# A change to a kernel

A Trainium2 kernel in Tile. Each change is traced through the code before it is run; then its result is given, and at the end why.

## The inputs

From the reference program:

~~~python
D_MODEL = 1024
BATCH = 1
SEQ = 512
DEPTH = 2
GRID_W = 64
CTX_LEN = 256
HEAD_DIM = 64
ROPE_THETA = 10000.0
Q_BLOCK = 128
EPS = 1e-6
B_WIDTH = D_MODEL // 4
B_GROUPS = 4
B_GROUP_DIM = B_WIDTH // B_GROUPS
POOL_WINDOWS = (2, 4, 8, 16)
A_WIDTH = D_MODEL - B_WIDTH
A_Q_HEADS = A_WIDTH // HEAD_DIM
A_KV_HEADS = A_Q_HEADS // 3
A_GROUP = A_Q_HEADS // A_KV_HEADS
A_KV_WIDTH = A_KV_HEADS * HEAD_DIM
A_IN_WIDTH = A_WIDTH + 2 * A_KV_WIDTH + B_WIDTH
D_CH = D_MODEL // 4
C_QK_DIM = HEAD_DIM
C_V_DIM = 2 * HEAD_DIM
C_WIDTH = D_MODEL - D_CH
C_HEADS = C_WIDTH // C_V_DIM
CONV_WIDTH = 31
C_IN_WIDTH = 3 * C_WIDTH + 2 * D_CH
FFN_HIDDEN = -(-8 * D_MODEL // (3 * 256)) * 256
ALPHA = (2.0 * DEPTH) ** 0.25
BETA = (8.0 * DEPTH) ** -0.25
F32 = jnp.float32
RET_HEADS = 4
RET_HEAD_DIM = D_MODEL // 2 // RET_HEADS
RET_VALUE_DIM = D_MODEL // 2 // RET_HEADS
RET_CHUNK = 128
RET_WIDTH = RET_HEADS * RET_VALUE_DIM
WIN_Q_HEADS = 8
WIN_KV_HEADS = 2
WINDOW = 128
N_GROUPS = 4
def setup_inputs(seed=0):
    out = dict(first_inputs(seed))
    for name, value in second_inputs(seed + 1).items():
        if name != "x":
            out[name + "_2"] = value
    return out
def setup_inputs(seed=0):
    import zlib
    import numpy as np
    out = dict(_drawn_inputs(seed))
    spreads = {}
    factors = {'ctx': 2.786,
     'ab_q_gain': 8.0,
     'ab_k_gain': 8.0,
     'ab_pool_scale': 7.62,
     'cd_lambda_q1': 3.876,
     'cd_lambda_k1': 8.0,
     'cd_lambda_q2': 8.0,
     'cd_lambda_k2': 8.0,
     'cd_subln_gain': 6.868,
     'cd_conv_b': 8.0,
     'cd_conv_ln_g': 8.0,
     'cd_conv_ln_b': 25.54,
     'ada_b': 3.278,
     'ret_gn_gain_2': 7.971,
     'sink_logit_2': 21.692,
     'router_coarse_b_2': 20.701,
     'router_fine_b_2': 7.745}
    for name, (base, spread) in spreads.items():
        noise = np.random.default_rng([zlib.crc32(name.encode()), seed]).standard_normal(out[name].shape)
        drawn = base * np.exp(spread * noise) if base else spread * noise
        out[name] = jnp.asarray(drawn.astype(out[name].dtype))
    for name, factor in factors.items():
        out[name] = (out[name] * factor).astype(out[name].dtype)
    return out
~~~

## The kernel

This version passes the check below. Parts that the changes do not touch are left out, as marked.

~~~python
import math
from contextlib import ExitStack
import numpy as np
import concourse.bass as bass
import concourse.tile as tile
from concourse import mybir
from concourse.bass import ds
from concourse._compat import with_exitstack
F32 = mybir.dt.float32
F32R = mybir.dt.float32r
BF16 = mybir.dt.bfloat16
I32 = mybir.dt.int32
AF = mybir.ActivationFunctionType
ALU = mybir.AluOpType
AX = mybir.AxisListType
PSUM = bass.MemoryType.PSUM
P = 128
D = 1024
KB = D // P
N_LAT, N_CTX = 512, 256
N_ALL = N_LAT + N_CTX
ALPHA = (2.0 * 2) ** 0.25
# ... lines 23 to 62 left out
        for n, t0, tiles in ((N_CTX, 0, 2), (N_LAT, 2, 4)):
# ... lines 64 to 93 left out
    def at(self, part, k, c0, n, nk=1):
# ... lines 95 to 102 left out
class Kern:
    PAGES, PAIRS = 29, 4
    def __init__(self, ctx, tc, I, out, dbg):
        self.ctx, self.tc, self.nc, self.I, self.out, self.dbg = ctx, tc, tc.nc, I, out, dbg or {}
        e = ctx.enter_context
        self.per = e(tc.tile_pool(reuse_waits="tile", name="per", bufs=1))
        self.rawp = e(tc.tile_pool(reuse_waits="tile", name="rawp", bufs=4))
        self.small = e(tc.tile_pool(reuse_waits="tile", name="small", bufs=4))
        self.half = e(tc.tile_pool(reuse_waits="tile", name="half", bufs=3))
        self.ring = e(tc.tile_pool(reuse_waits="tile", name="ring", bufs=self.PAIRS))
        self.arena = e(tc.tile_pool(reuse_waits="tile", name="arena", bufs=self.PAGES))
        self.ps = e(tc.tile_pool(reuse_waits="tile", name="ps", bufs=4, space=PSUM))
    def pt(self, name, shape, dt=F32):
        return self.per.tile(shape, dt, name=name, tag=name, bufs=1)
    def sm(self, shape, name, dt=F32, bufs=4):
        return self.small.tile(shape, dt, name=name, tag=name, bufs=bufs)
    def pg(self, shape, dt, name):
        return self.arena.tile(shape, dt, name=name, tag="pg")
    def hp(self, shape, name, dt=F32, ring="ha"):
        return self.half.tile(shape, dt, name=name, tag=ring, bufs=2 if ring == "ha" else 3)
    def rg(self, shape, dt, name, r):
        return self.ring.tile(shape, dt, name=name, tag=f"r{r}")
    def b1(self, name="b1"):
        return self.ps.tile([P, 512], F32, name=name, tag="b1", bufs=4)
    def b2(self, name="b2"):
        return self.ps.tile([P, 1024], F32, name=name, tag="b2", bufs=2)
    def raw(self, src, a, b, eng=None):
        t = self.rawp.tile([P, 2048], F32, name="raw", tag="raw")
        v = t[:, :a * b].rearrange("p (a b) -> p a b", a=a)
        (eng or self.nc.sync).dma_start(v, src)
        return v
    def bc_row(self, row_ap, n, name, scale=None):
# ... lines 135 to 147 left out
    def split(self, src, shape, name="w"):
        nc = self.nc
        hi, lo = self.rg(shape, F32R, name + "h", 0), self.rg(shape, F32R, name + "l", 1)
        nc.scalar.activation(hi, src, AF.Copy)
        nc.vector.tensor_sub(lo, src, hi.bitcast(F32))
        return hi, lo
# ... lines 154 to 158 left out
    def mm3(self, out, ah, al, bh, bl, start, stop):
        mm = self.nc.tensor.matmul
        mm(out, ah, bh, start=start, stop=False)
        mm(out, ah, bl, start=False, stop=False)
        mm(out, al, bh, start=False, stop=stop)
    def evac_hilo(self, hi, lo, ps, scale=None):
# ... lines 165 to 171 left out
    def put_cat(self, cat, k0, nk, c0, ps, scale=None):
# ... lines 173 to 181 left out
        nc, I = self.nc, self.I
# ... lines 183 to 187 left out
        self.ident = self.sq[:, 0, :]
# ... lines 189 to 192 left out
        ps = self.b1()
# ... lines 194 to 199 left out
        nc, I = self.nc, self.I
# ... lines 201 to 213 left out
        ps = self.b1()
# ... lines 215 to 229 left out
        nc, I = self.nc, self.I
# ... lines 231 to 257 left out
    def mod_cols(self, l, which, lc, lnkey, name):
# ... lines 259 to 266 left out
        else:
            lg = self.col(lnkey[0], lnkey[2]).rearrange("p (q j) -> p q j", q=2)
# ... lines 269 to 293 left out
        nc.scalar.activation(z, x, AF.Identity, bias=sd[:, 2:3], scale=sd[:, 1:2])
# ... lines 295 to 329 left out
    def proj_tile(self, parts, X, t0, n, name="pj"):
        ps = self.b1(name)
# ... lines 332 to 356 left out
    def ffn(self, l, X, tiles, first, x, g2, pre, tail):
        nc, I = self.nc, self.I
# ... lines 359 to 365 left out
        def gemm1(pr):
# ... lines 367 to 371 left out
            for c0, n in chunks:
                for j in range(2):
                    if j not in W:
                        W[j] = (self.split(rg[:, :, j * P:(j + 1) * P], [P, KB, P]),
                                self.split(ra[:, :, j * P:(j + 1) * P], [P, KB, P]))
                    if c0 >= N_CTX and H[1][j] is None:
                        H[1][j] = self.pg([P, 2, 512], F32R, "hl")
                    ps = self.b2("ag")
                    for o, (wh, wl) in ((512, W[j][0]), (0, W[j][1])):
                        for k in range(KB):
                            self.mm3(ps[:, o:o + n], wh[:, k, :], wl[:, k, :], X.at(0, k, c0, n), X.at(1, k, c0, n),
                                     k == 0, k == KB - 1)
# ... lines 384 to 387 left out
                    nc.scalar.activation(hh, sg[:, :n], AF.Copy)
                    nc.vector.tensor_sub(hpart(H, j, 1, c0, n), sg[:, :n], hh.bitcast(F32))
            return H
        def gemm2(pr, H, tail):
            rw = self.raw(w_out[pr * 256:(pr + 1) * 256, :].rearrange("(j p) f -> p j f", p=P), 2, D)
            wp = [self.split(rw[:, j, :].rearrange("p (a f) -> p a f", a=2), [P, 2, 512]) for j in range(2)]
            if pr == npair - 1:
                pre()
            for t in tiles:
                for o in range(2):
                    ps = self.b1("y")
                    for j in range(2):
                        self.mm3(ps, hpart(H, j, 0, t * P, P), hpart(H, j, 1, t * P, P), wp[j][0][:, o, :], wp[j][1][:, o, :],
# ... lines 401 to 416 left out
    def rope_pair(self, x, C, S, m, w):
        nc = self.nc
        g, h = x.shape[1], x.shape[2]
# ... lines 420 to 423 left out
        for a in range(m):
            for s in range(2):
                nc.gpsimd.tensor_mul(ov[:, :, :, a, s, :], xv[:, :, :, a, 1 - s, :],
                                     sv[:, :, a, s, :].unsqueeze(2).to_broadcast([P, g, h, w]))
        nc.vector.tensor_mul(t1, x, C.unsqueeze(2).to_broadcast([P, g, h, 2 * m * w]))
        nc.vector.tensor_add(x, t1, t2)
    def rms_heads(self, x, d, eng=None):
        nc = self.nc
        g = x.shape[1]
# ... lines 433 to 437 left out
        ss = self.sm([P, 2, 16], "ss")
        nc.vector.reduce_sum(ss[:, 0, :g], sq, axis=AX.X)
        nc.scalar.activation(ss[:, 0, :g], ss[:, 0, :g], AF.Sqrt, bias=self.eps[:, 0:1], scale=1.0 / d)
        nc.vector.reciprocal(ss[:, 1, :g], ss[:, 0, :g])
        nc.vector.tensor_mul(x, x, ss[:, 1, :g].unsqueeze(2).to_broadcast([P, g, d]))
    def flip(self, dst, srcs, eng):
        nc = self.nc
        ps = self.b1("fl")
        n = len(srcs) * P
        for j, s in enumerate(srcs):
            nc.tensor.transpose(ps[:, j * P:(j + 1) * P], s.bitcast(F32), self.ident)
        if eng == 0:
            nc.scalar.activation(dst, ps[:, :n], AF.Copy)
        else:
            nc.vector.tensor_copy(dst, ps[:, :n])
    def flip_rows(self, pr, s_n, PT, c0):
        nc = self.nc
        for a in range(0, s_n, 4):
            b = min(s_n, a + 4)
            tp = self.b1("pt")
            for s in range(a, b):
                nc.tensor.transpose(tp[:, (s - a) * P:(s - a + 1) * P], pr[:, s * P:(s + 1) * P], self.ident)
            src = tp[:, :(b - a) * P].rearrange("p (s q) -> p s q", q=P)
            if a == 0:
                nc.scalar.activation(PT[:, a:b, c0:c0 + P], src, AF.Copy)
            else:
                nc.vector.tensor_copy(PT[:, a:b, c0:c0 + P], src)
    def soft_exp(self, ps, n, scale):
        nc = self.nc
        nm = self.sm([P, 4], "nm")
        nc.vector.tensor_reduce(nm[:, 0:1], ps[:, :n], axis=AX.X, op=ALU.max, negate=True)
        if scale != 1.0:
            nc.vector.tensor_scalar(nm[:, 1:2], nm[:, 0:1], scale, None, op0=ALU.mult)
        b = nm[:, 1:2] if scale != 1.0 else nm[:, 0:1]
        pr = self.rg([P, 768], F32, "pr", 0)
        nc.scalar.activation(pr[:, :n], ps[:, :n], AF.Exp, bias=b, scale=scale, accum_out=nm[:, 2:3])
        nc.vector.reciprocal(nm[:, 3:4], nm[:, 2:3])
        return pr, nm
    def x_load(self, ts, src):
        self.x = {t: self.pg([P, D], F32, f"x{t}") for t in ts}
# ... lines 478 to 483 left out
        I = self.I
        return I["ctx"][0, t * P:(t + 1) * P, :] if t < 2 else I["x"][0, (t - 2) * P:(t - 1) * P, :]
    def start0(self):
        nc, tc = self.nc, self.tc
        steps = self.ada_start(0)
        x0 = [self.pg([P, D], F32, "x0") for t in range(6)]
        for t in range(6):
            nc.scalar.dma_start(x0[t], self.x_src(t))
        lat = [self.pg([P, 2, 512], F32, "xr") for _ in range(4)]
        cx = [self.pg([P, 4, 256], F32, "xr") for _ in range(2)]
        for t in range(6):
            for h in range(2):
                ps = self.b1("tr")
                for j in range(4):
                    k = 4 * h + j
                    nc.tensor.transpose(ps[:, j * P:(j + 1) * P], x0[t][:, k * P:(k + 1) * P], self.ident)
                if t < 2:
                    nc.scalar.activation(cx[h][:, :, t * P:(t + 1) * P], ps.rearrange("p (k f) -> p k f", k=4), AF.Copy)
                else:
                    for i in range(2):
                        nc.scalar.activation(lat[2 * h + i][:, :, (t - 2) * P:(t - 1) * P],
                                             ps[:, 256 * i:256 * i + 256].rearrange("p (k f) -> p k f", k=2), AF.Copy)
# ... lines 506 to 508 left out
        X = XT(self)
        for lc in (1, 0):
            G, B = GB[lc]
            c0, n = (0, 256) if lc else (256, 512)
            for k in range(KB):
                v = cx[k // 4][:, k % 4, :] if lc else lat[k // 2][:, k % 2, :]
                h = X.at(0, k, c0, n)
                nc.scalar.activation(h, v, AF.Identity, bias=B[:, k:k + 1], scale=G[:, k:k + 1])
                nc.vector.tensor_scalar(v, v, G[:, k:k + 1], B[:, k:k + 1], op0=ALU.mult, op1=ALU.add)
                nc.vector.tensor_sub(X.at(1, k, c0, n), v, h.bitcast(F32))
        return X, steps[8:]
    def layer0(self, X, extra):
        nc, I = self.nc, self.I
        extra = list(extra)
        RL = [self.pg([P, 4, 4, 64], F32, "RL") for _ in range(4)]
# ... lines 524 to 530 stand in the diff
        nc.gpsimd.tensor_scalar(gq, gq, 0.125, None, op0=ALU.mult)
        tab = self.pg([P, 2, 2, 4, 64], F32, "tab")
        for i, g in enumerate((gq, gk)):
            nc.gpsimd.tensor_mul(tab[:, i, 0], rope[:, :, 0:64], g.unsqueeze(1).to_broadcast([P, 4, 64]))
            for a in range(2):
                for s in range(2):
                    o = 32 * a + 16 * s
                    q = 32 * a + 16 * (1 - s)
                    nc.gpsimd.tensor_mul(tab[:, i, 1, :, o:o + 16], rope[:, :, 64 + o:80 + o],
                                         g[:, q:q + 16].unsqueeze(1).to_broadcast([P, 4, 16]))
        vu = [self.pg([P, 2, 512], F32, "vu") for _ in range(3)]
        def norm_rot(o):
            r = RC[o]
            self.rms_heads(r.rearrange("p t h d -> p (t h) d"), 64)
            for h0, nh, g in ((0, 8, gq),) if o == 0 else ((0, 4, gq), (4, 4, gk)):
                nc.vector.tensor_mul(r[:, :, h0:h0 + nh, :], r[:, :, h0:h0 + nh, :],
                                     g.unsqueeze(1).unsqueeze(1).to_broadcast([P, 2, nh, 64]))
# ... lines 548 to 550 left out
        def sink(o):
            def f(t, ps):
                if o == 2:
                    nc.scalar.activation(vu[t // 2][:, t % 2, :], ps, AF.Copy)
                    return
                if t < 2:
                    nc.scalar.activation(RC[o][:, t], ps.rearrange("p (h d) -> p h d", d=64), AF.Copy)
                    return
                for i in range(2):
                    nc.scalar.activation(RL[2 * o + i][:, t - 2], ps[:, 256 * i:256 * i + 256].rearrange("p (h d) -> p h d", d=64), AF.Copy)
# ... lines 561 to 574 left out
        for t0, nt in ((0, 2), (2, 4)):
# ... lines 576 to 580 left out
            for b in range(2):
                ps = self.b1("pool")
# ... lines 583 to 591 left out
                nc.scalar.activation(pl[:, :n], ps[:, :n], AF.Copy)
                ps = self.b1("mix")
                nc.tensor.matmul(ps[:, :n], wpool[:, b, :], pl[:, :n], start=True, stop=True)
                self.evac_hilo(cat.at(0, 6 + b, t0 * P, n), cat.at(1, 6 + b, t0 * P, n), ps[:, :n], scale=self.vs[:, b:b + 1])
        def halves(h):
            return (slice(0, 2), RC[h // 8][:, :, h % 8, :]), (slice(2, 6), RL[h // 4][:, :, h % 4, :])
        def flip_k(kv):
            kT = []
            ks = [self.rg([P, 6, 2, 64], F32R, "ks", 1) for _ in range(2)]
            for ts, r in halves(12 + kv):
                rk = r.unsqueeze(2).to_broadcast([P, ts.stop - ts.start, 2, 64])
                nc.scalar.activation(ks[0][:, ts], rk, AF.Copy)
# ... lines 604 to 610 left out
        def flip_q(h):
            qs = self.rg([P, 6, 2, 64], F32R, "qs", 1)
            for ts, r in halves(h):
                nc.scalar.activation(qs[:, ts, 0, :], r, AF.Copy)
# ... lines 615 to 619 left out
        def weigh(hp, t):
            n = (2 if t < 2 else 6) * P
            out = []
            for h in (2 * hp, 2 * hp + 1):
                ps = self.b2("sc")
# ... lines 625 to 633 left out
        def attend(hp, t, rows):
# ... lines 635 to 639 left out
            ps = self.b1("o")
# ... lines 641 to 649 left out
        for hp in range(6):
            for t in range(6):
                rows = weigh(hp, t)
                for _ in range(min(2, len(extra))):
                    extra.pop(0)()
# ... lines 655 to 663 left out
        while extra:
            extra.pop(0)()
# ... lines 666 to 671 left out
    def residual(self, tiles, gain, bias):
        gb, bb = self.bc_row(gain, D, "lng", ALPHA), self.bc_row(bias, D, "lnb", ALPHA)
        for t in tiles:
            self.affine(self.nc.gpsimd, self.x[t], self.x[t], gb, bb)
    def first(self):
        nc, I = self.nc, self.I
        X, steps = self.start0()
        tiles = range(6)
# ... lines 680 to 686 left out
        X = XT(self)
# ... lines 688 to 694 left out
        def pre():
# ... lines 696 to 704 left out
        self.ffn(0, X, tiles, ((0, N_CTX), (N_CTX, N_LAT)), x, [g2[c] for c in lc], pre, tail)
# ... lines 706 to 711 left out
        X = XT(self)
# ... lines 713 to 728 left out
    def layer1(self, X):
        nc, I = self.nc, self.I
# ... lines 731 to 740 left out
        def put_heads(dst, t, ps, scale=1.0):
# ... lines 742 to 789 left out
        def s_u(t, ps):
# ... lines 791 to 793 left out
            tp = self.b1("zt")
# ... lines 795 to 879 left out
        nc, I = self.nc, self.I
# ... lines 881 to 928 left out
    def decay(self):
        nc, I = self.nc, self.I
        a = I["ret_decay_logit_2"]
        x = self.sm([P, 8], "dlx", bufs=1)
        nc.gpsimd.dma_start(x, bass.AP(tensor=a.tensor, offset=a.offset, ap=[[0, P], [1, 8]]))
# ... lines 934 to 936 left out
        nc.scalar.activation(y, w, AF.Exp, scale=-1.0)
# ... lines 938 to 947 left out
        lg = self.sm([P, 8], "dlg", bufs=1)
# ... lines 949 to 962 left out
    def even(self, X):
        nc, I = self.nc, self.I
# ... lines 965 to 976 left out
        sl = I["sink_logit_2"]
        nc.gpsimd.dma_start(sink, bass.AP(tensor=sl.tensor, offset=sl.offset, ap=[[0, P], [1, 8]]))
# ... lines 979 to 982 left out
        def s_qb(t, ps):
            for i in range(2):
                nc.scalar.activation(QB[i][:, t - 2], ps[:, 256 * i:256 * i + 256].rearrange("p (h d) -> p h d", d=64), AF.Copy,
                                     scale=0.125)
                if t == 5:
                    self.rope_pair(QB[i], rope[1][:, :, 0:64], rope[1][:, :, 64:128], 1, 32)
        def s_a(dst, scale):
            def f(t, ps):
# ... lines 991 to 995 left out
                tp = self.b1("tr")
# ... lines 997 to 1032 left out
        def window(t, qT, kT):
# ... lines 1034 to 1038 left out
            for h in range(8):
# ... lines 1040 to 1052 left out
                nc.vector.reduce_max(nm[:, 0, h:h + 1], ps[:, :n], axis=AX.X)
# ... lines 1054 to 1060 left out
            for pair in range(4):
                PT = self.pg([P, 2, 3, P], F32, "wPT")
                for i in range(2):
                    h = 2 * pair + i
                    nc.vector.tensor_scalar(prs[h], prs[h], nm[:, 4, h:h + 1], None, op0=ALU.mult)
                    tp = self.b1("wt")
                    for s in range(nb):
                        nc.tensor.transpose(tp[:, s * P:(s + 1) * P], prs[h][:, s * P:(s + 1) * P], self.ident)
                    if i:
                        nc.vector.tensor_copy(PT[:, i, :nb, :], tp[:, :n].rearrange("p (s q) -> p s q", q=P))
                    else:
                        nc.scalar.activation(PT[:, i, :nb, :], tp[:, :n].rearrange("p (s q) -> p s q", q=P), AF.Copy)
                ps = self.b1("wo")
# ... lines 1074 to 1081 left out
        kaT = [self.pg([P, 2, 512], F32, "kaT") for _ in range(2)]
# ... lines 1083 to 1090 left out
        va = [self.pg([P, 2, 512], F32, "va") for _ in range(2)]
        self.proj(w_in, 1024, 512, X, lat, s_v)
        gng = self.bc_row(I["ret_gn_gain_2"][0:1], 512, "gng")
        ga = [self.pg([P, 2, 512], F32, "ga") for _ in range(2)]
        self.proj(w_in, 1536, 512, X, lat, s_g)
        Y = [self.pg([P, 2, 4, P], F32, "Y") for _ in range(2)]
        for h in range(4):
            AT = [self.pg([P, 2, 512], F32, "AT") for _ in range(2)]
            for jb in range(4):
                ps = self.b1("rs")
                nc.tensor.matmul(ps, kaT[h // 2][:, h % 2, jb * P:(jb + 1) * P], qaT[h // 2][:, h % 2, :], start=True, stop=True)
                nc.vector.tensor_mul(AT[jb // 2][:, jb % 2, :], ps, E[h][:, 384 - P * jb:896 - P * jb])
            ps = self.b1("ry")
# ... lines 1104 to 1107 left out
            mv = self.sm([P, 4, 2], "gmv")
            for t in range(4):
                st = self.sm([P, 6], "gst")
                nc.vector.bn_stats(st, ps[:, t * P:(t + 1) * P])
                nc.vector.bn_aggr(mv[:, t, :], st)
            sd = self.sm([P, 2, 4], "gsd")
# ... lines 1114 to 1118 left out
        for t in range(4):
            y = Y[t // 2][:, t % 2]
            nc.vector.tensor_mul(y, y, ga[t // 2][:, t % 2, :].rearrange("p (h d) -> p h d", d=P))
            tp = self.b1("yt")
            for h in range(4):
                nc.tensor.transpose(tp[:, h * P:(h + 1) * P], y[:, h, :], self.ident)
            self.put_cat(cat, 0, 4, N_CTX + t * P, tp.rearrange("p (h d) -> p h d", d=P))
        return cat
    def dft_consts(self):
        I = self.I
        u = self.raw(I["c_dft_s"].rearrange("(k p) f -> p k f", p=P), 4, 512)
        s = [self.split_pg(u[:, 2 * i:2 * i + 2, :], [P, 2, 512], "dft") for i in range(2)]
        u = self.raw(I["c_dft_d"].rearrange("(k p) f -> p k f", p=P), 2, 512)
        return s, self.split_pg(u, [P, 2, 512], "dft")
    def fourier(self, xs, consts):
        nc = self.nc
        cs_, (dh, dl) = consts
        G, B = self.col("ln2_gain_2", 0), self.sm([P, 2, KB], "dc", bufs=1)
        nc.vector.tensor_scalar(B[:, 0], self.col("ln2_bias_2", 0), math.sqrt(512.0), None, op0=ALU.mult)
        X = XT(self)
        for g in range(4):
            ah, al = self.pg([P, 2, 512], F32R, "ah"), self.pg([P, 2, 512], F32R, "al")
            for b in range(2):
                f0 = (2 * g + b) * P
                ps = self.b1("f1")
                for t in range(4):
                    sh, sl = cs_[t // 2]
                    self.mm3(ps, xs[t][0][:, f0:f0 + P], xs[t][1][:, f0:f0 + P], sh[:, t % 2, :], sl[:, t % 2, :], t == 0, t == 3)
# ... lines 1147 to 1149 left out
                nc.vector.tensor_scalar(v, ps[:, 0:1], G[:, k:k + 1], B[:, 0, k:k + 1], op0=ALU.mult, op1=ALU.add)
                nc.scalar.activation(h0, v, AF.Copy)
                nc.vector.tensor_sub(al[:, b, 0:1], v, h0.bitcast(F32))
            for b in range(2):
                k = 2 * g + b
                cs, sn = slice(b * P, (b + 1) * P), slice(256 + b * P, 256 + (b + 1) * P)
                pq = self.b2("f2")
                for j in range(2):
                    self.mm3(pq[:, 0:258], dh[:, j, cs], dl[:, j, cs], ah[:, j, 0:258], al[:, j, 0:258], j == 0, j == 1)
                for j in range(2):
                    self.mm3(pq[:, 512:768], dh[:, j, sn], dl[:, j, sn], ah[:, j, 256:512], al[:, j, 256:512], j == 0, j == 1)
                q = self.hp([P, 256], "fq")
                nc.scalar.activation(q, pq[:, 512:768], AF.Copy)
# ... lines 1163 to 1167 left out
                nc.scalar.activation(h, y, AF.Copy)
                nc.gpsimd.tensor_sub(X.at(1, k, N_CTX, N_LAT), y, h.bitcast(F32))
        return X
    def moe_consts(self):
        nc = self.nc
        def io(name, shape, pattern, base, cm, dt=F32):
            t = self.pt(name, shape, dt)
            nc.gpsimd.iota(t, pattern=pattern, base=base, channel_multiplier=cm, allow_small_or_imprecise_dtypes=True)
# ... lines 1176 to 1179 left out
        self.pidx = io("pidx", [P, 1], [[0, 1]], 0, 1)
        self.tm = io("tm", [P, 4, 32], [[1, 4], [0, 32]], -32, 0)
        self.trib = self.pt("trib", [P, 2, P], BF16)
        nc.vector.tensor_copy(self.trib[:, 0, :], self.sq[:, 1, :])
        nc.vector.memset(self.trib[:, 1, :], 1.0)
    def mix_out(self, l, w, cat):
        I, x, nc = self.I, self.x, self.nc
        self.xTf = [self.pg([P, 2, 512], F32, "xTf") for _ in range(4)]
        self.xg = self.tc.dram_tile([N_LAT, D], F32, name=f"xg{l}")
        G, B = self.col("ln1_gain_2", l), self.col("ln1_bias_2", l)
        gb = self.bc_row(I["ln1_gain_2"][l:l + 1], D, "lng")
        bb = self.bc_row(I["ln1_bias_2"][l:l + 1], D, "lnb")
        wr = self.pg([P, KB + 1, 36], F32, "wr")
        nc.scalar.dma_start(wr[:, 0:KB, 0:4], I["router_coarse_w_2"][l].rearrange("(k p) e -> p k e", p=P))
        nc.scalar.dma_start(wr[:, 0:KB, 4:36], I["router_fine_w_2"][l].rearrange("(k p) e -> p k e", p=P))
        for nm, c0, n in (("router_coarse_b_2", 0, 4), ("router_fine_b_2", 4, 32)):
            a = I[nm][l:l + 1]
# ... lines 1197 to 1202 stand in the diff
                ps = self.b1("tr")
                for j in range(4):
                    nc.tensor.transpose(ps[:, j * P:(j + 1) * P], z[:, (4 * h + j) * P:(4 * h + j + 1) * P], self.ident)
                for j in range(4):
                    k = 4 * h + j
                    dst, src = self.xTf[k // 2][:, k % 2, (t - 2) * P:(t - 1) * P], ps[:, j * P:(j + 1) * P]
                    if h:
# ... lines 1210 to 1231 stand in the diff
        def sc(i, n):
            return scr[:, i, :4 * n].rearrange("p (t e) -> p t e", t=4)
        L, FM, oh0, oh1, M, T2 = (sc(i, 36 if i == 0 else 32) for i in range(6))
        C, F = L[:, :, 0:4], L[:, :, 4:36]
        def b4(a, n):
            return a.unsqueeze(2).to_broadcast([P, 4, n])
        def first_max(oh, src, m, n, w):
            nc.vector.reduce_max(m, src, axis=AX.X)
            nc.vector.tensor_tensor(oh, src, b4(m, n), op=ALU.is_equal)
            nc.vector.tensor_mul(oh, oh, w.unsqueeze(1).to_broadcast([P, 4, n]))
            v = self.sm([P, 4], "fm")
            nc.vector.reduce_max(v, oh, axis=AX.X)
            nc.vector.tensor_tensor(oh, oh, b4(v, n), op=ALU.is_equal)
        ohg, cm, ec = tl([P, 4, 4], "ohg"), tl([P, 4], "cm"), tl([P, 4, 4], "ec")
        first_max(ohg, C, cm, 4, self.wt[:, 0:4])
        pen = tl([P, 4, 4], "pen")
        nc.vector.tensor_scalar(pen, ohg, -1.0, 1.0e30, op0=ALU.add, op1=ALU.mult)
        F4, M4 = F.rearrange("p t (g e) -> p t g e", g=4), FM.rearrange("p t (g e) -> p t g e", g=4)
        nc.vector.tensor_tensor(M4, F4, ohg.unsqueeze(3).to_broadcast([P, 4, 4, 8]), op=ALU.mult)
        nc.vector.tensor_tensor(M4, M4, pen.unsqueeze(3).to_broadcast([P, 4, 4, 8]), op=ALU.add)
        m1, m2 = tl([P, 4], "m1"), tl([P, 4], "m2")
        first_max(oh0, FM, m1, 32, self.wt)
        nc.vector.scalar_tensor_tensor(FM, oh0, -3.0e30, FM, op0=ALU.mult, op1=ALU.add)
        first_max(oh1, FM, m2, 32, self.wt)
        nc.vector.tensor_add(M, oh0, oh1)
        Mb = tl([P, 4, 32], "Mb", BF16)
        nc.vector.tensor_copy(Mb, M)
        ps = self.b1("cnt")
        for t in range(4):
            for u in range(t + 1):
                nc.tensor.matmul(ps[:, t * 32:(t + 1) * 32], self.trib[:, 0 if u == t else 1, :], Mb[:, u, :],
                                 start=(u == 0), stop=(u == t))
        for t in range(4):
            nc.tensor.matmul(ps[:, 128:160], self.trib[:, 1, :], Mb[:, t, :], start=(t == 0), stop=(t == 3))
        nc.vector.scalar_tensor_tensor(T2.rearrange("p t e -> p (t e)"), ps[:, 0:128], 1.0, M.rearrange("p t e -> p (t e)"),
                                       op0=ALU.add, op1=ALU.mult)
        nc.vector.tensor_scalar(self.posm, T2, -1.0, None, op0=ALU.add)
# ... lines 1269 to 1277 stand in the diff
        nc.vector.reduce_sum(pg, ec, axis=AX.X)
        nc.vector.reciprocal(pg, pg)
        g = tl([P, 4, 4], "g")
        nc.vector.tensor_sub(g[:, 0], m2, m1)
        nc.scalar.activation(g[:, 1], g[:, 0], AF.Exp)
        nc.vector.tensor_scalar(g[:, 0], g[:, 1], 1.0, None, op0=ALU.add)
        nc.vector.reciprocal(g[:, 0], g[:, 0])
        nc.vector.tensor_mul(g[:, 2], g[:, 0], pg)
        nc.vector.tensor_mul(g[:, 3], g[:, 1], g[:, 2])
        nc.vector.tensor_mul(oh0, oh0, b4(g[:, 2], 32))
# ... lines 1288 to 1297 stand in the diff
            return self.small.tile(shape, dt, name=name, tag=name, bufs=1)
        va = tl([P, 3, 32], "va")
        for i in range(3):
            nc.vector.tensor_scalar(va[:, i, :], cnt, float(P * (i + 1)), None, op0=ALU.is_gt)
        no = tl([P, 1], "no")
        nc.vector.reduce_sum(no, va, axis=AX.XY)
        nc.vector.tensor_mul(va, va, self.cand)
        top, e8, c8, t8 = tl([P, 8], "top"), tl([P, 8], "e8"), tl([P, 8], "c8"), tl([P, 8], "t8")
        nc.vector.max(top, va.rearrange("p a b -> p (a b)"))
        nc.vector.tensor_scalar(e8, top, -1.0, 1000.0, op0=ALU.mult, op1=ALU.add)
        nc.vector.tensor_scalar(c8, e8, 32.0, None, op0=ALU.is_ge)
        nc.vector.tensor_scalar(t8, e8, 64.0, None, op0=ALU.is_ge)
        nc.vector.tensor_add(c8, c8, t8)
        nc.vector.scalar_tensor_tensor(e8, c8, -32.0, e8, op0=ALU.mult, op1=ALU.add)
        nc.vector.tensor_scalar(self.tabf, c8, 128.0, 128.0, op0=ALU.mult, op1=ALU.add)
        nc.vector.tensor_copy(self.tabi[:, 0, :], e8[0:1])
# ... lines 1314 to 1362 stand in the diff
        h = self.hp([P, 4, P], "h", ring="hb")
        sg = self.hp([P, 512], "sg")
        nc.scalar.activation(sg, pgu[:, 0:512], AF.Silu)
        nc.vector.tensor_mul(h.rearrange("p k f -> p f k"), sg.rearrange("p (f k) -> p f k", k=4),
                             pgu[:, 512:1024].rearrange("p (f k) -> p f k", k=4))
        tp = self.b1("ht")
        for j in range(4):
            nc.tensor.transpose(tp[:, j * P:(j + 1) * P], h[:, j, :], self.ident)
        hl = self.pg([P, 2, 4, P], F32R, "htl")
        self.evac_hilo(hl[:, 0], hl[:, 1], tp.rearrange("p (j s) -> p j s", j=4))
# ... lines 1373 to 1381 stand in the diff
                for o in range(2):
                    self.mm3(pd[o], hl[:, 0, k, :], hl[:, 1, k, :], wh[:, o, :], wl[:, o, :], k == 0, k == 3)
        y = self.pg([P, D], F32, "y")
        for o in range(2):
            nc.scalar.activation(y[:, o * 512:(o + 1) * 512], pd[o], AF.Identity, scale=gate)
        return nc.gpsimd.indirect_dma_start(out=yb[:, :], out_offset=bass.IndirectOffsetOnAxis(ap=idx[:, 1:2], axis=0),
                                            in_=y, in_offset=None, bounds_check=2 * N_LAT - 1, oob_is_err=False)
    def moe(self, l, late, done):
        nc, tc = self.nc, self.tc
        x = self.x
# ... lines 1392 to 1403 stand in the diff
            ev = nc.values_load(self.tabi[0:1, 0, ds(i, 1)], min_val=0, max_val=31,
                                skip_runtime_bounds_check_because="an entry of the list of valid chunks")
            off = self.sm([P, 1], "off", bufs=1)
            nc.vector.tensor_copy(off, self.tabf[:, ds(i, 1)])
            slot = self.slots(ev, XE[2], off)
            self.expert_down(l, yb, ev, slot, self.expert_up(l, ev, slot))
        sc, hid = [], {}
        for e in range(N_EXP + 1):
# ... lines 1412 to 1418 stand in the diff
                    tc.declare_no_dep(s.ins, o.ins, reason="each slot has a row of its own")
                sc.append(s)
            if e == N_EXP - 3:
                late()
        ys = {}
        for t in range(4):
            ys[t] = [self.pg([P, D], F32, "ys") for _ in range(2)]
            for k in range(2):
                (nc.sync if k else nc.scalar).dma_start(ys[t][k], yb[k * N_LAT + t * P:k * N_LAT + (t + 1) * P, :])
        for t in range(4):
            xt = x[t + 2]
            for k in range(2):
                self.wide(lambda e, c: e.tensor_add(xt[:, c], xt[:, c], ys[t][k][:, c]))
            done(t, self.ln_z(xt, 1))
    def wide(self, op):
        op(self.nc.vector, slice(0, 704))
        op(self.nc.gpsimd, slice(704, D))
    def second(self, X):
        nc, I = self.nc, self.I
# ... lines 1438 to 1443 left out
        def done0(t, z):
            xs[t] = self.split_pg(z, [P, D], "fx")
            x[t + 2] = z
        self.moe(0, lambda: st.update(dft=self.dft_consts()), done0)
        X = self.fourier(xs, st["dft"])
# ... lines 1449 to 1451 left out
        def rows():
            st["g"] = self.bc_row(I["ln2_gain_2"][1:2], D, "lng")
            st["b"] = self.bc_row(I["ln2_bias_2"][1:2], D, "lnb")
# ... lines 1455 to 1459 left out
def whole(k):
    k.consts()
    k.second(k.first())
# ... lines 1463 to 1465 left out
_OUT = ((1, N_LAT, D), "float32")
_NAMES = [
# ... lines 1468 to 1472 left out
    "router_coarse_b_2", "router_fine_w_2", "router_fine_b_2", "expert_w_gate_2", "expert_w_up_2", "expert_w_down_2",
]
def kernel(**inputs):
# ... lines 1476 to 1481 left out
    for name, a in given.items():
        arrays[f"in_{name}_dram"] = a
        aps[name] = nc.dram_tensor(f"in_{name}_dram", a.shape, mybir.dt.from_np(a.dtype), kind="ExternalInput").ap()
# ... lines 1485 to 1488 left out
~~~

## The check

Each version is built for the chip and then run in the instruction-level simulator with its race detector on. The run must end, and the outputs must be finite and agree with the reference within bounds. A version can fail by a data race, a semaphore race, a deadlock, NaN or inf, wrong values, a read of memory that it has not written, or a refusal by the build. The simulator fills memory that was never written with NaN and refuses most reads of bytes that still belong to an earlier tile. Tile gives a tile its slot at its first write; tiles of one tag take their slots in the order in which the code first writes them, while other ready work may be reordered; a deadlock over slots is found when the kernel is built.

## Change 1, to the kernel above

~~~diff
--- before.py
+++ after.py
@@ -524,7 +524,8 @@
         RC = [self.pg([P, 2, 8, 64], F32, "RC") for _ in range(2)]
         rope = self.pg([P, 4, 128], F32, "rope")
         nc.gpsimd.dma_start(rope, I["c_rope"][:, :, 0:128])
-        gq, gk = self.sm([P, 64], "gq", bufs=1), self.sm([P, 64], "gk", bufs=1)
+        gqk = self.pg([P, 2, 64], F32, "gqk")
+        gq, gk = gqk[:, 0, :], gqk[:, 1, :]
         for g, nm in ((gq, "ab_q_gain"), (gk, "ab_k_gain")):
             a = I[nm]
             nc.gpsimd.dma_start(g, bass.AP(tensor=a.tensor, offset=a.offset, ap=[[0, P], [1, 64]]))
@@ -1197,6 +1198,12 @@
             nc.scalar.dma_start(wr[:, KB, c0:c0 + n], bass.AP(tensor=a.tensor, offset=a.offset, ap=[[0, P], [1, n]]))
         self.scr = self.pg([P, 7, 144], F32, "scr")
         logits = self.scr[:, 0, :].rearrange("p (t e) -> p t e", t=4)
+        def logit(t):
+            ps = self.b2("lg")
+            for k in range(KB):
+                nc.tensor.matmul(ps[:, 0:36], self.xTf[k // 2][:, k % 2, (t - 2) * P:(t - 1) * P], wr[:, k, :],
+                                 start=(k == 0), stop=(k == KB - 1))
+            nc.vector.tensor_add(logits[:, t - 2, :], ps[:, 0:36], wr[:, KB, :])
         def after(t):
             z = self.ln_z(x[t], 1)
             for h in range(2):
@@ -1210,22 +1217,18 @@
                         nc.scalar.activation(dst, src, AF.Identity, bias=B[:, k:k + 1], scale=G[:, k:k + 1])
                     else:
                         nc.vector.tensor_scalar(dst, src, G[:, k:k + 1], B[:, k:k + 1], op0=ALU.mult, op1=ALU.add)
-            ps = self.b2("lg")
-            for k in range(KB):
-                nc.tensor.matmul(ps[:, 0:36], self.xTf[k // 2][:, k % 2, (t - 2) * P:(t - 1) * P], wr[:, k, :],
-                                 start=(k == 0), stop=(k == KB - 1))
-            nc.vector.tensor_add(logits[:, t - 2, :], ps[:, 0:36], wr[:, KB, :])
+            if t > 2:
+                logit(t - 1)
             self.affine(nc.vector if t == 5 else nc.gpsimd, x[t], z, gb, bb)
-            xp = self.pg([P, KB, P], F32, "xp")
-            nc.scalar.activation(xp, x[t].rearrange("p (f k) -> p k f", k=KB), AF.Copy)
-            nc.scalar.dma_start(self.xg[(t - 2) * P:(t - 1) * P, :], xp.rearrange("p k f -> p (k f)"))
+            nc.sync.dma_start(self.xg[(t - 2) * P:(t - 1) * P, :], x[t])
         self.out_proj(w, cat, range(2, 6), x, None, after)
+        logit(5)
     def route(self, l):
         nc, I = self.nc, self.I
         def tl(shape, name, dt=F32):
             return self.small.tile(shape, dt, name=name, tag=name, bufs=1)
         self.posm = tl([P, 4, 32], "posm")
-        self.info = tl([P, 4, 32, 6], "info", BF16)
+        self.info, self.gates = tl([P, 4, 32, 3], "info", BF16), tl([P, 4, 32, 3], "gates", BF16)
         self.tabf = tl([P, 8], "tabf")
         self.tabi = tl([1, 2, 8], "tabi", I32)
         scr = self.scr
@@ -1269,9 +1272,18 @@
         cnt = tl([P, 32], "cntb")
         nc.vector.tensor_copy(cnt, ps[:, 128:160])
         nc.vector.tensor_mul(T2, M, self.tm)
-        nc.vector.tensor_copy(self.info[:, :, :, 5], T2)
+        nc.vector.tensor_copy(self.info[:, :, :, 2], T2)
         nc.vector.scalar_tensor_tensor(self.info[:, :, :, 0], oh1, 4.0, T2, op0=ALU.mult, op1=ALU.add)
         nc.vector.tensor_scalar(self.info[:, :, :, 1], M, self.pidx, None, op0=ALU.mult)
+        self.gate_src = C, cm, ec, m1, m2, oh0, oh1
+        return cnt
+    def gate_parts(self):
+        nc = self.nc
+        C, cm, ec, m1, m2, oh0, oh1 = self.gate_src
+        def tl(shape, name):
+            return self.small.tile(shape, F32, name=name, tag=name, bufs=1)
+        def b4(a, n):
+            return a.unsqueeze(2).to_broadcast([P, 4, n])
         nc.vector.tensor_tensor(ec, C, b4(cm, 4), op=ALU.subtract)
         nc.scalar.activation(ec, ec, AF.Exp)
         pg = tl([P, 4], "pg")
@@ -1288,10 +1300,9 @@
         nc.vector.tensor_mul(oh1, oh1, b4(g[:, 3], 32))
         nc.vector.tensor_add(oh0, oh0, oh1)
         for i in range(3):
-            nc.vector.tensor_copy(self.info[:, :, :, 2 + i], oh0)
+            nc.vector.tensor_copy(self.gates[:, :, :, i], oh0)
             if i < 2:
-                nc.vector.tensor_sub(oh0, oh0, self.info[:, :, :, 2 + i])
-        return cnt
+                nc.vector.tensor_sub(oh0, oh0, self.gates[:, :, :, i])
     def overflow_table(self, cnt):
         nc = self.nc
         def tl(shape, name, dt=F32):
@@ -1314,49 +1325,68 @@
         nc.vector.tensor_copy(self.tabi[:, 1, :], no[0:1].to_broadcast([1, 8]))
     def slots(self, e, xe, off=None):
         nc = self.nc
-        sel = self.sm([P, 4, P], "sele", BF16, bufs=2)
+        sel = self.sm([P, 4, P], "sele", BF16, bufs=3)
         if off is None:
             pe, inf = self.posm[:, :, e:e + 1], self.info[:, :, e, :]
         else:
             pe = self.sm([P, 4, 1], "pe", bufs=1)
             nc.vector.tensor_scalar(pe, self.posm[:, :, ds(e, 1)], off, None, op0=ALU.subtract)
-            inf = self.sm([P, 4, 6], "inf", BF16, bufs=1)
+            inf = self.sm([P, 4, 3], "inf", BF16, bufs=1)
             nc.vector.tensor_copy(inf, self.info[:, :, ds(e, 1), :].rearrange("p t o c -> p t (o c)"))
         for t in range(4):
             nc.vector.tensor_scalar(sel[:, t, :], self.iota_s, pe[:, t, :], None, op0=ALU.is_equal)
         ps = self.b1("inf")
         for t in range(4):
-            nc.tensor.matmul(ps[:, 0:6], sel[:, t, :], inf[:, t, :], start=(t == 0), stop=(t == 3))
-        iv = self.sm([P, 10], "iv")
-        nc.vector.tensor_copy(iv[:, 0:6], ps[:, 0:6])
-        nc.vector.scalar_tensor_tensor(iv[:, 6:7], iv[:, 5:6], 128.0, iv[:, 1:2], op0=ALU.mult, op1=ALU.add)
-        nc.vector.scalar_tensor_tensor(iv[:, 7:8], iv[:, 0:1], 128.0, iv[:, 1:2], op0=ALU.mult, op1=ALU.add)
-        nc.vector.tensor_scalar(iv[:, 8:9], iv[:, 6:7], 0.0, self.pidx, op0=ALU.is_ge, op1=ALU.mult)
+            nc.tensor.matmul(ps[:, 0:3], sel[:, t, :], inf[:, t, :], start=(t == 0), stop=(t == 3))
+        iv = self.sm([P, 6], "iv")
+        nc.vector.tensor_copy(iv[:, 0:3], ps[:, 0:3])
+        nc.vector.scalar_tensor_tensor(iv[:, 3:4], iv[:, 2:3], 128.0, iv[:, 1:2], op0=ALU.mult, op1=ALU.add)
+        nc.vector.scalar_tensor_tensor(iv[:, 4:5], iv[:, 0:1], 128.0, iv[:, 1:2], op0=ALU.mult, op1=ALU.add)
+        nc.vector.tensor_scalar(iv[:, 5:6], iv[:, 3:4], 0.0, self.pidx, op0=ALU.is_ge, op1=ALU.mult)
         idx = self.sm([P, 2], "idx", I32)
-        nc.vector.tensor_scalar(idx, iv[:, 6:8], 4096.0, iv[:, 8:9], op0=ALU.add, op1=ALU.add)
-        nc.vector.reduce_sum(iv[:, 9:10], iv[:, 2:5], axis=AX.X)
+        nc.vector.tensor_scalar(idx, iv[:, 3:5], 4096.0, iv[:, 5:6], op0=ALU.add, op1=ALU.add)
         nc.gpsimd.indirect_dma_start(out=xe, out_offset=None, in_=self.xg[:, :],
                                      in_offset=bass.IndirectOffsetOnAxis(ap=idx[:, 0:1], axis=0),
                                      bounds_check=N_LAT - 1, oob_is_err=False)
-        return xe, idx, iv[:, 9:10]
-    def units(self, name, l, e, k):
+        return xe, idx, sel
+    def gate(self, e, sel):
+        nc = self.nc
+        gat = self.gates[:, :, e, :] if isinstance(e, int) else self.sm([P, 4, 3], "gat", BF16, bufs=1)
+        if not isinstance(e, int):
+            nc.vector.tensor_copy(gat, self.gates[:, :, ds(e, 1), :].rearrange("p t o c -> p t (o c)"))
+        ps = self.b1("gat")
+        for t in range(4):
+            nc.tensor.matmul(ps[:, 0:3], sel[:, t, :], gat[:, t, :], start=(t == 0), stop=(t == 3))
+        g = self.sm([P, 1], "gate")
+        nc.vector.reduce_sum(g, ps[:, 0:3], axis=AX.X)
+        return g
+    def unit(self, name, l, e, k, u):
         es = slice(e, e + 1) if isinstance(e, int) else ds(e, 1)
         w = self.I[name][l, es].rearrange("o (p k) f -> p (o k) f", p=P)
-        return [self.raw(w[:, u * k // 2:(u + 1) * k // 2, :], k // 2, 4096 // k) for u in range(2)]
-    def expert_up(self, l, e, slot):
-        nc = self.nc
-        xe = slot[0]
+        return self.raw(w[:, u * k // 2:(u + 1) * k // 2, :], k // 2, 4096 // k)
+    def preload(self, l):
+        r = {("expert_w_gate_2", 1): None, ("expert_w_up_2", 0): None}
+        g = self.unit("expert_w_gate_2", l, 0, 8, 0)
+        for name, u in r:
+            r[name, u] = self.unit(name, l, 0, 8, u)
+        return r, [self.split(g[:, 2 * s:2 * s + 2, :], [P, 2, 512]) for s in range(2)]
+    def expert_up(self, l, e, slot, pre=None):
+        nc = self.nc
+        xk = slot[0].rearrange("p (f k) -> p k f", k=KB)
         xh, xl = self.pg([P, KB, P], F32R, "xeh"), self.pg([P, KB, P], F32R, "xel")
         for h in range(2):
             tp = self.b1("xt")
             for j in range(4):
-                nc.tensor.transpose(tp[:, j * P:(j + 1) * P], xe[:, (4 * h + j) * P:(4 * h + j + 1) * P], self.ident)
+                nc.tensor.transpose(tp[:, j * P:(j + 1) * P], xk[:, 4 * h + j, :], self.ident)
             self.evac_hilo(xh[:, 4 * h:4 * h + 4, :], xl[:, 4 * h:4 * h + 4, :], tp.rearrange("p (k s) -> p k s", k=4))
         pgu = self.b2("gu")
         for o, name in ((0, "expert_w_gate_2"), (512, "expert_w_up_2")):
-            for u, r in enumerate(self.units(name, l, e, 8)):
+            for u in range(2):
+                first = pre and o + u == 0
+                if not first:
+                    r = pre and pre[0].get((name, u)) or self.unit(name, l, e, 8, u)
                 for s in range(2):
-                    wh, wl = self.split(r[:, 2 * s:2 * s + 2, :], [P, 2, 512])
+                    wh, wl = pre[1][s] if first else self.split(r[:, 2 * s:2 * s + 2, :], [P, 2, 512])
                     for j in range(2):
                         k = 4 * u + 2 * s + j
                         self.mm3(pgu[:, o:o + 512], xh[:, k, :], xl[:, k, :], wh[:, j, :], wl[:, j, :], k == 0, k == KB - 1)
@@ -1373,9 +1403,11 @@
         return hl
     def expert_down(self, l, yb, e, slot, hl):
         nc = self.nc
-        xe, idx, gate = slot
+        xe, idx, sel = slot
+        gate = self.gate(e, sel)
         pd = [self.b1("dn"), self.b1("dn")]
-        for u, r in enumerate(self.units("expert_w_down_2", l, e, 4)):
+        for u in range(2):
+            r = self.unit("expert_w_down_2", l, e, 4, u)
             for j in range(2):
                 wh, wl = self.split(r[:, j, :].rearrange("p (a f) -> p a f", a=2), [P, 2, 512])
                 k = 2 * u + j
@@ -1392,12 +1424,12 @@
         XE = [self.pg([P, D], F32, "XE") for _ in range(3)]
         for b in XE:
             nc.gpsimd.memset(b, 0.0)
-        for t in range(2, 6):
-            nc.gpsimd.tensor_scalar(x[t], x[t], ALPHA, None, op0=ALU.mult)
         cnt = self.route(l)
         yb = tc.dram_tile([2 * N_LAT, D], F32, name=f"yb{l}")
         sl = [self.slots(e, XE[e % 3]) for e in range(2)]
         self.overflow_table(cnt)
+        self.gate_parts()
+        pre = self.preload(l)
         n = nc.values_load(self.tabi[0:1, 1, 0:1], min_val=0, max_val=7,
                            skip_runtime_bounds_check_because="chunks past the first hold over 128 of 1024 slots each")
         with tc.For_i(0, n) as i:
@@ -1412,7 +1444,9 @@
             if e + 2 < N_EXP:
                 sl.append(self.slots(e + 2, XE[(e + 2) % 3]))
             if e < N_EXP:
-                hid[e] = self.expert_up(l, e, sl[e])
+                hid[e] = self.expert_up(l, e, sl[e], None if e else pre)
+            if 2 <= e < 6:
+                nc.scalar.activation(x[e], x[e], AF.Copy, scale=ALPHA)
             if e > 0:
                 s = self.expert_down(l, yb, e - 1, sl[e - 1], hid.pop(e - 1))
                 for o in sc:
~~~

### Trace

1. Hunks in order.
 a. layer0: `gq`, `gk` move from two `small` tiles to one arena page `gqk` (tag "pg", 29 slots).
 b. mix_out: `logit(t)` is split out (tag "b2", `xTf`, `wr`, `scr`) and runs one tile late. `xp` is dropped and `x[t]` goes to `xg` from `nc.sync`.
 c. route: `info` shrinks to 3 columns and a new bf16 `gates` has 3. The gate arithmetic moves to `gate_parts`.
 d. slots: "sele" goes from 2 to 3 bufs, `iv` from 10 to 6 columns, `inf` to 3 columns. `sel` is returned.
 e. New `gate` (tags "b1", "gat", "gate"), `unit` and `preload` (tags "raw", "r0", "r1"). `expert_up` reads `xk` with a step of 8.
 f. expert_down: calls `gate`, then takes two "dn" tiles of tag "b1".
 g. moe: the ALPHA scaling moves into the expert loop on ScalarE. `gate_parts` and `preload` come before the `For_i`.

2. Hunk a. Is each byte of `gqk` that is read also written? Two DMAs of 64 columns write `gqk[:, 0]` and `gqk[:, 1]` before `nc.gpsimd.tensor_scalar(gq, gq, 0.125, ...)`. Visible pages during the projections: RL 4, RC 2, rope 1, gqk 1, tab 1, vu 3, so 12. X as hi and lo of 1024 x 768 fp32 is 48 KiB per partition, 12 pages of 4 KiB. The sum is 24 of 29. Temporaries in left-out lines are not counted, so the printed lines show no overrun.

3. Hunk b. Does each logit get its operands? `after(3)` calls `logit(2)`, `after(4)` calls `logit(3)`, `after(5)` calls `logit(4)`, and `logit(5)` follows `out_proj`. Columns 2..5 of `xTf` are each written in the `after` of their own t. All four rows of `logits` are filled before `route`. Closed by the trailing `logit(5)`.

4. Layout of `xg`. The old row stored x[f*8+k] at k*128+f, and chunk k was transposed. The new row is x itself, and `slot[0].rearrange("p (f k) -> p k f", k=KB)` picks x[f*8+k] for chunk k. The values are the same. A later element step of 8 inside a partition is an ordinary free dimension for TensorE, and dim 0 still steps partitions. Closed.

5. Hunk c. Columns: 0 holds oh1*4+T2, 1 holds M*pidx, 2 holds T2 (old 5). `iv[:, 3:4]` uses columns 2 and 1, `iv[:, 4:5]` uses 0 and 1, and `iv[:, 5:6]` is the empty-slot term. `idx` takes `iv[:, 3:5]`, the same pair as the old 6:8. `gate_parts` takes `C, cm, ec, m1, m2, oh0, oh1` from `self.gate_src`. `oh0` and `oh1` are overwritten only after `info` and M have been built from them. `gates` is written in full by i = 0, 1, 2 before the first `gate`. Closed.

6. preload. The gate unit 0 raw tile is freed after its two splits. The other two raw tiles stay held across the `For_i`, leaving 2 of 4 raw slots. Two of 4 pairs of r0/r1 are held, leaving 2. Inside the loop, `expert_up` and `expert_down` take one raw tile and one pair at a time and release them after the matmuls, so progress is possible. Assigning to existing keys while iterating over `r` does not change its size. Expert 0 then uses `pre[1][s]` for k 0..3, and the loaded tiles for gate unit 1 and up unit 0. Closed.

7. ALPHA scaling. `if 2 <= e < 6` scales x[2], x[3], x[4] and x[5] once each, before the `wide` adds. The `xg` DMA reads `x[t]` earlier in the code, and that WAR is tracked. Closed.

8. Lifetime of `sel`. Formerly its last reader was the "inf" matmul inside `slots`, so 2 bufs sufficed. Its last reader is now `nc.tensor.matmul(ps[:, 0:3], sel[:, t, :], gat[:, t, :], ...)` in `gate`, called from `expert_down(e - 1)`. Are 3 bufs enough?
 Before the loop, `slots(0)` and `slots(1)` make sel0 and sel1 live. In the `For_i` body a third is taken and is released by its own `expert_down`. That fits 3.
 e = 0: `slots(2)` writes sel2, with 0, 1, 2 live and 3 of 3 used. `expert_up(0)` runs and no down is called.
 e = 1: `slots(3)` writes sel3 first in the code. sel0 still awaits `gate(0, sel0)`, which comes later in the same trip inside `expert_down(0)`. Four are live: 0, 1, 2, 3.
 A middle trip e = 10: `slots(12)` needs a slot while 9, 10, 11 are held, and 9 is released only in `expert_down(9)`. The same shape holds for `idx`, which has the default 4 bufs and so exactly fits e-1..e+2. "sele" has one fewer.

9. Could the scheduler run `gate(0)` before sel3's first write and so free the slot? The matmuls of `gate(0)` read sel0 and `gates`, both ready. Their output is `self.b1("gat")`, of tag "b1". `slots(3)` takes `ps = self.b1("inf")`, also of tag "b1", and it is earlier in the code than the "gat" tile of `gate(0)`. Tiles of one tag are first written in code order, so "gat"(0) cannot be first written before "inf"(3).
 "inf"(3) is first written by `matmul(ps[:, 0:3], sel[:, t, :], inf[:, t, :])` with sel3 as operand.
 The cycle: sel3's first write waits for the release of sel0; that release waits for the "gat"(0) matmuls; "gat"(0) waits its turn behind "inf"(3); "inf"(3) waits for sel3. Reordering other ready work does not break it, since every edge is data, slot or tag order.

10. Remaining places. PSUM tags stay at 4 x 1 and 2 x 2 banks. In `expert_down`, "gat" and two "dn" need 3 of 4 "b1" slots. `reduce_sum(g, ps[:, 0:3])` is a VectorE read of PSUM with one tensor input, legal. In `small`, "sele" adds 1 KiB and `gq`/`gk` give back 512 bytes. Apart from `info` and the new `gates`, which cancel, the remaining changes are tens of bytes per slot. The total cannot be formed, because the `per` tiles are left out, and growth is small.

11. Weighing. Values, indices and writers all close. The slot cycle of steps 8 and 9 is met at e = 1 of the expert loop and does not depend on timing. It is found when the kernel is built, before any simulation. A space refusal is only possible, with nothing printed to support it. The forecast is a deadlock over the "sele" slots.

Verdict before the run: it deadlocks (chance of passing: 4 in 100).

### Result

The version deadlocked.

~~~text
DeadlockException: Deadlock detected!
Tile raw_17250 (needed by I-17188, BassTileLoopBlock from kernel.py::1435) is waiting for a slot of tag 'raw' (without tag= or offset=, a tile's tag is its name) of pool 'rawp' (bufs=4); only 2 of that tag's slots are held (by raw_17169, raw_17171), but this control-flow block can't start until as many are free as its body uses.
If the tiles on a line above must be live at the same time, raise bufs= for their tag or give some of them another tag.
  line 1520, in kernel: with tile.TileContext(nc) as tc:
~~~

## Trying a fix

The message says the loop block cannot start: "raw" has 4 slots, and `raw_17169` and `raw_17171` hold 2. The body calls `unit` four times in `expert_up` and twice in `expert_down`, so it claims all 4. `pre = self.preload(l)` keeps gate unit 1 and up unit 0 loaded until expert 0, after `with tc.For_i(0, n) as i:`. Its two splits likewise hold two r0/r1 pairs. The block waits for readers behind it; step 6 missed this. Storage outside both rings keeps the early loads and splits: arena pages. A second slip is that of steps 8 and 9: `slots(e + 2)` comes before `gate(e - 1, sel)`, wanting a fourth "sele". Taking the gate first leaves three live and needs no further SBUF.

~~~diff
--- before.py
+++ after.py
@@ -1366,9 +1366,13 @@
         return self.raw(w[:, u * k // 2:(u + 1) * k // 2, :], k // 2, 4096 // k)
     def preload(self, l):
-        r = {("expert_w_gate_2", 1): None, ("expert_w_up_2", 0): None}
+        r = {}
         g = self.unit("expert_w_gate_2", l, 0, 8, 0)
-        for name, u in r:
-            r[name, u] = self.unit(name, l, 0, 8, u)
-        return r, [self.split(g[:, 2 * s:2 * s + 2, :], [P, 2, 512]) for s in range(2)]
+        for name, u in (("expert_w_gate_2", 1), ("expert_w_up_2", 0)):
+            w = self.I[name][l, 0:1].rearrange("o (p k) f -> p (o k) f", p=P)
+            r[name, u] = [self.pg([P, 2, 512], F32, "prw") for _ in range(2)]
+            for s in range(2):
+                k = 4 * u + 2 * s
+                self.nc.sync.dma_start(r[name, u][s], w[:, k:k + 2, :])
+        return r, [self.split_pg(g[:, 2 * s:2 * s + 2, :], [P, 2, 512], "prs") for s in range(2)]
     def expert_up(self, l, e, slot, pre=None):
         nc = self.nc
@@ -1384,8 +1388,12 @@
             for u in range(2):
                 first = pre and o + u == 0
-                if not first:
-                    r = pre and pre[0].get((name, u)) or self.unit(name, l, e, 8, u)
+                held = pre[0].get((name, u)) if pre else None
+                if not first and held is None:
+                    r = self.unit(name, l, e, 8, u)
                 for s in range(2):
-                    wh, wl = pre[1][s] if first else self.split(r[:, 2 * s:2 * s + 2, :], [P, 2, 512])
+                    if first:
+                        wh, wl = pre[1][s]
+                    else:
+                        wh, wl = self.split(r[:, 2 * s:2 * s + 2, :] if held is None else held[s], [P, 2, 512])
                     for j in range(2):
                         k = 4 * u + 2 * s + j
@@ -1404,6 +1412,5 @@
     def expert_down(self, l, yb, e, slot, hl):
         nc = self.nc
-        xe, idx, sel = slot
-        gate = self.gate(e, sel)
+        xe, idx, gate = slot
         pd = [self.b1("dn"), self.b1("dn")]
         for u in range(2):
@@ -1439,7 +1446,10 @@
             nc.vector.tensor_copy(off, self.tabf[:, ds(i, 1)])
             slot = self.slots(ev, XE[2], off)
+            slot = (*slot[:2], self.gate(ev, slot[2]))
             self.expert_down(l, yb, ev, slot, self.expert_up(l, ev, slot))
         sc, hid = [], {}
         for e in range(N_EXP + 1):
+            if e > 0:
+                sl[e - 1] = (*sl[e - 1][:2], self.gate(e - 1, sl[e - 1][2]))
             if e + 2 < N_EXP:
                 sl.append(self.slots(e + 2, XE[(e + 2) % 3]))
~~~

No preloaded tile then holds a raw slot or an r0/r1 pair at the block. The preload takes 4 pages for raw halves and 4 for splits. With 4 of x, 3 XE, 1 scr and 4 in the body that makes 20 of 29. "sele" peaks at 3, in the block and in the expert loop. Risks are the left-out body of `split_pg`, uncounted live pages and the SBUF total of the change itself. They look moderate. Chance of passing: 77 in 100.

The patched version passed the check.

The run confirms that the patched version builds and agrees with the reference in the simulator; it was not run on a chip. The patch cures the fault and keeps the early loads and early splits, at the price of eight arena pages. `gate(e - 1, ...)` now takes its "b1" tile ahead of the one in `slots(e + 2)`. No run tested the two hunk groups apart, so the need for the "sele" reordering rests on the code.

## Why change 1 failed

The rule is the message's own: a control-flow block starts only when as many slots of a tag are free as its body uses. That the body gives its raw tiles back one by one therefore does not help, since its demand is counted before it starts. Before the change no raw tile was taken ahead of the loop for a reader behind it: `units` was called only inside `expert_up` and `expert_down`. The `r0`/`r1` pairs were in a like position, but the message names only `raw`, and no run tested the pairs alone.

The second fault follows from the rule that tiles of one tag are first written in code order. A slot must not wait for a reader that itself queues, in another tag, behind the new tile's reader. Earlier, `slots` held the last reader of `sel`, which kept the lines safe with two buffers.

On a chip. The build stops while the instructions are being ordered, so no program exists and nothing reaches a chip.

The trace in hindsight. Deadlock was reached by a wrong cause: the message names tag `raw` at the loop block, not "sele".
Step 6 is right that 2 of 4 raw slots are left, and false at "so progress is possible" and "Closed". Its "release them after the matmuls" is wrong for raw tiles, whose last reader is `split`.
Step 11 is false at "met at e = 1": the loop block comes earlier and stops the build.
Steps 8 and 9 decided the forecast. Their cycle, four `sel` tiles against three slots, stands on the printed code but was not run. The patched version lacks it: `gate(e - 1, ...)` comes before `slots(e + 2)`, so three are live.
The space doubt of step 11 did not show: the patched version, with three "sele" buffers, was built and passed.

To carry over. When a change keeps pool tiles alive across a `For_i` whose body uses the same tag, count the slots that the whole body uses as needed at once, at most the tag's `bufs`, and add those held by earlier tiles that the body does not use and whose last reader stands after the loop. The sum, with a tile that the body itself uses counted once, must not exceed `bufs` where those readers cannot be reordered ahead of the loop.
